# A change to a kernel

A Trainium2 kernel in raw Bass. Each change is traced through the code before it is run; then its result is given, and at the end why.

## The inputs

From the reference program:

~~~python
D_MODEL = 1024
BATCH = 1
SEQ = 1024
DEPTH = 1
N_HEADS = 8
HEAD_DIM = 64
N_KV_HEADS = 2
GROUP = N_HEADS // N_KV_HEADS
ATTN_WIDTH = N_HEADS * HEAD_DIM
KV_WIDTH = 2 * N_KV_HEADS * HEAD_DIM
N_NSA_BRANCHES = 3
CMP_BLOCK = 32
CMP_STRIDE = 16
CMP_HIDDEN = 64
SEL_BLOCK = 64
SEL_TOP_N = 16
WINDOW = 512
Q_BLOCK = 128
POOL_GROUPS = 4
POOL_GROUP_DIM = 128
POOL_WIDTH = POOL_GROUPS * POOL_GROUP_DIM
POOL_WINDOWS = (2, 4, 8, 16)
N_MIXERS = 2
D_FF = 4 * D_MODEL
IN_WIDTH = ATTN_WIDTH + N_NSA_BRANCHES * KV_WIDTH + N_NSA_BRANCHES * N_HEADS + POOL_WIDTH + N_MIXERS * D_MODEL
EPS = 1e-6
NEG = -1e30
FORCE = 1e6
kernel_name = "nsa_pool_gated_hybrid"
_drawn_inputs = setup_inputs
def setup_inputs(seed: int = 0) -> dict:
    key = jax.random.key(seed)
    ks = jax.random.split(key, 16)
    def nrm(k, shape, fan_in):
        return jax.random.normal(k, shape, jnp.float32) * (fan_in ** -0.5)
    def gain(k, shape):
        return 1.0 + 0.02 * jax.random.normal(k, shape, jnp.float32)
    return {
        "x": jax.random.normal(ks[0], (BATCH, SEQ, D_MODEL), jnp.float32),
        "norm1_g": gain(ks[1], (DEPTH, D_MODEL)),
        "w_in": nrm(ks[2], (DEPTH, D_MODEL, IN_WIDTH), D_MODEL),
        "cmp_pe": 0.02 * jax.random.normal(ks[3], (DEPTH, 2, CMP_BLOCK, HEAD_DIM), jnp.float32),
        "cmp_w1": nrm(ks[4], (DEPTH, 2, CMP_BLOCK, HEAD_DIM, CMP_HIDDEN), CMP_BLOCK * HEAD_DIM),
        "cmp_w2": nrm(ks[5], (DEPTH, 2, CMP_HIDDEN, HEAD_DIM), CMP_HIDDEN),
        "w_attn_proj": nrm(ks[6], (DEPTH, ATTN_WIDTH, D_MODEL), ATTN_WIDTH),
        "w_pool": nrm(ks[7], (DEPTH, POOL_GROUPS, POOL_GROUP_DIM, POOL_GROUP_DIM), POOL_GROUP_DIM),
        "pool_scale": gain(ks[8], (DEPTH, POOL_WIDTH)),
        "w_pool_proj": nrm(ks[9], (DEPTH, POOL_WIDTH, D_MODEL), POOL_WIDTH),
        "w_out": nrm(ks[10], (DEPTH, D_MODEL, D_MODEL), D_MODEL),
        "norm2_g": gain(ks[11], (DEPTH, D_MODEL)),
        "w_ff1": nrm(ks[12], (DEPTH, D_MODEL, D_FF), D_MODEL),
        "w_ff2": nrm(ks[13], (DEPTH, D_FF, D_MODEL), D_FF),
        "final_g": gain(ks[14], (D_MODEL,)),
    }
def setup_inputs(seed=0):
    import zlib
    import numpy as np
    out = dict(_drawn_inputs(seed))
    spreads = {}
    factors = {'norm1_g': 4.742,
     'cmp_pe': 200.0,
     'pool_scale': 18.338,
     'norm2_g': 13.312,
     'final_g': 23.653}
    for name, (base, spread) in spreads.items():
        noise = np.random.default_rng([zlib.crc32(name.encode()), seed]).standard_normal(out[name].shape)
        drawn = base * np.exp(spread * noise) if base else spread * noise
        out[name] = __import__('jax').numpy.asarray(drawn.astype(out[name].dtype))
    for name, factor in factors.items():
        out[name] = (out[name] * factor).astype(out[name].dtype)
    return out
~~~

## The kernel

This version passes the check below. Parts that the changes do not touch are left out, as marked.

~~~python
import concourse.bass as bass
from concourse import mybir
from contextlib import ExitStack
def hybrid_trunk(nc, x, norm1_g, w_in, cmp_pe, cmp_w1, cmp_w2, w_attn_proj, w_pool, pool_scale,
                 w_pool_proj, w_out, norm2_g, w_ff1, w_ff2, final_g, out):
    f32 = mybir.dt.float32
    f32r = mybir.dt.float32r
    ALU = mybir.AluOpType
    ACT = mybir.ActivationFunctionType
    P = 128
    S, D = x.shape[1], x.shape[2]
    KT = D // P
    TT = S // P
    HALF = 512
    FF = w_ff1.shape[2]
    HEADS, HD, GROUPS = 8, 64, 2
    GR = HEADS // GROUPS
    WIN_TILES = 512 // P
    NCMP, CSTRIDE, CBLOCK = 63, 16, 32
    CP = 64
    NEG = -1e30
    EPS = 1e-6
    O_GATE = HEADS * HD + 3 * 2 * GROUPS * HD
    O_POOL = O_GATE + 3 * HEADS
    O_MERGE = O_POOL + 512
    NG = 3 * HEADS
    PAD = 16
    U_POOL, U_GATE, U_KC, U_VC, U_KS, U_VS, U_KW, U_VW, U_Q = 0, 4, 5, 6, 7, 8, 9, 10, 11
    N1 = 15
    NZ = N1
    N3 = NZ + 2 * KT
    N4 = N3 + KT
    N5 = N4 + KT
    ROUNDS = FF // D
# ... lines 35 to 41 stand in the diff
    w_pp_u = w_pool_proj[0].rearrange("(k p) n -> p k n", p=P)
    w_out_u = w_out[0].rearrange("(k p) n -> p k n", p=P)
    w_ff1_u = w_ff1[0].rearrange("(k p) n -> p k n", p=P)
    w_ff2_u = w_ff2[0].rearrange("(k p) n -> p k n", p=P)
    ctx = ExitStack()
    with ctx:
        def sem(name):
            return ctx.enter_context(nc.semaphore(name))
        START = (nc.sbuf_base + 63) // 64 * 64
        END = nc.sbuf_usable_end
        cursor = [START]
        def size_of(shape):
            n = 4
            for d in shape[1:]:
                n *= d
            return (n + 31) // 32 * 32
        def place(name, shape, dt=f32):
            off = cursor[0]
# ... lines 60 to 70 stand in the diff
        g2, psc = gcol[:, 0:KT], gcol[:, KT:]
        qscale = place("qscale", [P, N1])
# ... lines 73 to 89 stand in the diff
        TW = place("TW", [P, (WIN_TILES + 1) * P])
        TC = place("TC", [P, TT, CP])
        REGION = cursor[0]
        ORDER = [7, 1, 6, 2, 5, 3, 4, 0]
        ITER = [(g, i) for g in range(GROUPS) for i in ORDER]
# ... lines 95 to 99 left out
        def n_row(i):
            return n_slc(i) + n_win(i) + CP
# ... lines 102 to 106 left out
        vC = place("vC", [CP, GROUPS, 2 * HD], f32r)
        QUERIES = cursor[0]
        qraw = place("qraw", [P, 2, GR, P])
        qh = place("qh", [P, 2, GR, P], f32r)
        ql = place("ql", [P, 2, GR, P], f32r)
        STAGE = cursor[0]
        PB.append(place("prob1", [P, GR, n_row(3)]))
# ... lines 114 to 125 stand in the diff
        assert after_x == QUERIES and cursor[0] <= STAGE
        cursor[0] = STAGE
        g1b = place("g1b", [P, D])
        sqj = place("sqj", [P, D])
        grow = place("grow", [KT + 4, P])
        g1row = place("g1row", [1, D])
        cursor[0] = REGION
        up = place("up", [P, 4, PAD + S])
        tA = place("tA", [P, PAD + S])
        tB = place("tB", [P, PAD + S])
        icnt = place("icnt", [P, 4, PAD])
        wp = place("wp", [P, 4, P])
        gate_t = place("gate_t", [P, TT * NG])
        assert cursor[0] <= after_x
        cursor[0] = STAGE
        stage = place("stage", [P, 2, S])
        ldA = place("ldA", [P, GROUPS, S])
        ldB = place("ldB", [P, GROUPS, S])
        gtd = place("gtd", [NG, S])
        pe2 = place("pe2", [P, 2, CBLOCK // 2])
        cb = place("cb", [HD, 2])
# ... lines 147 to 152 stand in the diff
        ohi = place("ohi", [P, 4, S], f32r)
        olo = place("olo", [P, 4, S], f32r)
        ylo = place("ylo", [P, 4, S], f32r)
        RAW = cursor[0]
        xT = place("xT", [P, KT, S])
        TAIL = cursor[0]
# ... lines 159 to 162 left out
        cursor[0] = QUERIES - size_of([P, 2, S])
        oraw = [None, place("oraw1", [P, 2, S])]
        oraw[0] = place("oraw0", [P, 2, S])
        assert RAW <= QUERIES - size_of([P, 2, S]) and cursor[0] <= TAIL
        cursor[0] = ARENA
        h2hi = place("h2hi", [P, KT, S], f32r)
        h2lo = place("h2lo", [P, KT, S], f32r)
        assert cursor[0] == RAW
        cursor[0] = TAIL
# ... lines 172 to 174 left out
        r2 = place("r2", [P, S])
        sqt = place("sqt", [P, HALF])
        sqa = place("sqa", [P, S])
        cursor[0] = ARENA
        gfb = place("gfb", [P, D])
        sqo = place("sqo", [P, D])
        ost = place("ost", [P, 2, D])
        psU = ctx.enter_context(nc.psum_tensor("psU", [P, 4, HALF], f32))
        psX = ctx.enter_context(nc.psum_tensor("psX", [P, 4, HALF], f32))
        psS0 = psU[:, 0:2, :].rearrange("p b n -> p (b n)")
        psS1 = psU[:, 2:4, :].rearrange("p b n -> p (b n)")
        proj = nc.dram_tensor("proj_scratch", [N1 * P, S], f32).ap()
        oscr = nc.dram_tensor("attn_scratch", [HEADS * HD, S], f32).ap()
        zscr = nc.dram_tensor("gate_scratch", [2 * D, S], f32).ap()
        x_in = [sem(f"x_in{t}") for t in range(TT)]
# ... lines 190 to 195 left out
        chain_p, chain_v = sem("chain_p"), sem("chain_v")
        ss_ready, rms_ready, rstd_ready = sem("ss_ready"), sem("rms_ready"), sem("rstd_ready")
# ... lines 198 to 201 left out
        u_in, pool_w_in, pooled = sem("u_in"), sem("pool_w_in"), sem("pooled")
        gate_in, vs_in, vw_in, ks_in, kw_in = sem("gate_in"), sem("vs_in"), sem("vw_in"), sem("ks_in"), sem("kw_in")
        icnt_ready, pad_ready = sem("icnt_ready"), sem("pad_ready")
        st_z = [sem("st_z0"), sem("st_z1")]
# ... lines 206 to 212 stand in the diff
        s_slc, s_win, m_slc, m_win = sem("s_slc"), sem("s_win"), sem("m_slc"), sem("m_win")
        nb_ready, exp_done, p_ready = sem("nb_ready"), sem("exp_done"), sem("p_ready")
        t_done, pt_hi, pt_lo, pv_done = sem("t_done"), sem("pt_hi"), sem("pt_lo"), sem("pv_done")
        o_half, o_ready = sem("o_half"), sem("o_ready")
        st_o = [sem("st_o0"), sem("st_o1")]
        o_in, yo_hi, yo_lo, z_ready = [sem("o_in0"), sem("o_in1")], sem("yo_hi"), sem("yo_lo"), sem("z_ready")
# ... lines 219 to 227 left out
        gf_in, fin_t, fin_ss, fin_rms, fin_r, fin_o = (sem("gf_in"), sem("fin_t"), sem("fin_ss"),
                                                             sem("fin_rms"), sem("fin_r"), sem("fin_o"))
# ... lines 230 to 249 left out
        def branch_cols(i):
            a, b = n_slc(i), n_slc(i) + n_win(i)
            return (0, a), (a, b), (b, b + CP)
# ... lines 253 to 258 left out
        def fin_bank(t):
            return (psU if t >= 6 else psX)[:, 2 * (t % 2):2 * (t % 2) + 2].rearrange("p b n -> p (b n)")
        def turn_bank(t, q):
            return (psX[:, q], psX[:, 2 + q], psU[:, 2 + q])[t % 3]
        block = ctx.enter_context(nc.Block())
        @block.sync
        def _(sp):
            def load(n, src, slot):
                sp.wait_ge(w_hi, n - 1)
                sp.wait_ge(w_lo, n - 1)
                sp.dma_start(wraw[:, slot], src).then_inc(w_raw[slot], 16)
            sp.dma_start(g1row[:], norm1_g).then_inc(g1_in, 16)
            for t in range(TT // 2):
                sp.dma_start(xt[:, t, :], x[0, t * P:(t + 1) * P, :]).then_inc(x_in[t], 16)
            sp.dma_start(wraw[:, 0], w_in_u[:, :, bass.ds(proj_col(0), P)]).then_inc(w_raw[0], 16)
            for t in range(TT // 2, TT):
                sp.dma_start(xt[:, t, :], x[0, t * P:(t + 1) * P, :]).then_inc(x_in[t], 16)
            sp.dma_start(wraw[:, 1], w_in_u[:, :, bass.ds(proj_col(1), P)]).then_inc(w_raw[1], 16)
# ... lines 277 to 283 stand in the diff
            def load_unit(n):
                if n < N1:
                    load(n, w_in_u[:, :, bass.ds(proj_col(n), P)], n % 2)
                elif n < N3:
# ... lines 288 to 291 left out
            def load_parts(n, slot, low, high):
                sp.wait_ge(w_hi, n - 1)
                sp.wait_ge(w_lo, n - 1)
                sp.dma_start(wraw[:, slot, 0:4], low).then_inc(w_raw[slot], 16)
                sp.dma_start(wraw[:, slot, 4:8], high).then_inc(w_raw[slot], 16)
# ... lines 297 to 301 left out
            def load_shifted(dst, unit, s):
                src = rows(unit).rearrange("(g d) t -> d g t", d=HD)
                sp.dma_start(dst[0:HD], src).then_inc(s, 16)
                sp.dma_start(dst[HD:P, :, 0:S - 1], src[:, :, 1:S]).then_inc(s, 16)
            def load_twice(dst, unit, s):
                src = rows(unit).rearrange("(g d) t -> d g t", d=HD)
                for side in range(2):
                    sp.dma_start(dst[side * HD:(side + 1) * HD], src).then_inc(s, 16)
            def load_q(it):
# ... lines 311 to 313 left out
                src = proj[U_Q * P + g * GR * HD:U_Q * P + (g + 1) * GR * HD, i * P:(i + 1) * P]
                for side in range(2):
                    sp.dma_start(qraw[side * HD:(side + 1) * HD, it % 2], src.rearrange("(r d) t -> d r t", d=HD)) \
# ... lines 317 to 319 left out
            for n in range(N1):
# ... lines 321 to 329 left out
                if n == U_KC:
                    sp.dma_start(gtd[:], rows(U_GATE)[0:NG]).then_inc(gate_in, 16)
# ... lines 332 to 335 left out
                if n == 9:
                    sp.wait_ge(misc, M_KHID)
                    sp.dma_start(ldA[:, 0], rows(U_VS)).then_inc(vs_in, 16)
                if n == 10:
                    sp.wait_ge(misc, M_VHID)
# ... lines 341 to 344 left out
                if n == 12:
                    sp.wait_ge(misc, N_MISC)
# ... lines 347 to 349 left out
                    sp.wait_ge(misc_ev, N_MISC)
# ... lines 351 to 374 left out
            def load_o(g):
                for s in range(2):
                    sp.wait_ge(st_o[s], 16 * (NIT // GROUPS // 2) * (g + 1))
# ... lines 378 to 390 left out
            load_o(0)
            sp.wait_ge(pv_done, first_block[NIT])
            load_x(0, True, 0)
            load_x(1, True, 1)
# ... lines 395 to 400 stand in the diff
            load_x(2, False, 0)
            load_ab(N3 + 3, (N3 + 1) % 2, 3)
            load_gates(1, False)
            with sp.Fori(1, KT // 2 - 1) as j:
# ... lines 405 to 429 left out
            def store_out(t):
                sp.wait_ge(fin_o, t + 1)
                sp.dma_start(out[0, t * P:(t + 1) * P, :], ost[:, t % 2]).then_inc(st_out[t % 2], 16)
            for i in range(HALVES):
                m = i % KT
                load(NL + i, w_ff2_u[:, KT * (ROUNDS - 1):KT * ROUNDS, m * P:(m + 1) * P], (NL + i) % 2)
                if i == 3:
                    sp.wait_ge(u_done, 2 * NL)
                    sp.dma_start(gfb[:], final_g.partition_broadcast(P)).then_inc(gf_in, 16)
                if i >= HALVES - TT // 2:
                    store_out(i - (HALVES - TT // 2))
            for t in range(TT // 2, TT):
                store_out(t)
            for s in range(2):
                sp.wait_ge(st_out[s], 16 * TT // 2)
        @block.gpsimd
        def _(pool):
            count = [0]
            def link(ins):
                count[0] += 1
                ins.then_inc(chain_p, 1)
                pool.wait_ge(chain_p, count[0])
            link(pool.memset(ident[:], 0.0))
            link(pool.affine_select(out=ident[:], in_=ident[:], compare_op=ALU.not_equal, fill=1.0, base=0,
# ... lines 454 to 456 left out
            link(pool.memset(qscale[:], 1.0))
# ... lines 458 to 463 left out
            pool.iota(T1[:], pattern=[[1, S]], base=-(S - P), channel_multiplier=-1,
# ... lines 465 to 467 left out
            link(pool.iota(TC[:], pattern=[[-P, TT], [CSTRIDE, CP]], base=CBLOCK - 1, channel_multiplier=-1,
                           allow_small_or_imprecise_dtypes=True))
            pool.affine_select(out=T1[:], in_=T1[:], compare_op=ALU.is_ge, fill=NEG, base=S - P,
                               pattern=[[-1, S]], channel_multiplier=1)
            link(pool.affine_select(out=TW[:], in_=TW[:], compare_op=ALU.is_ge, fill=NEG, base=WIN_TILES * P,
                                    pattern=[[-1, (WIN_TILES + 1) * P]], channel_multiplier=1))
            link(pool.affine_select(out=TC[:], in_=TC[:], compare_op=ALU.is_ge, fill=NEG, base=-(CBLOCK - 1),
                                    pattern=[[P, TT], [-CSTRIDE, CP]], channel_multiplier=1))
            link(pool.affine_select(out=TW[:, 0:P], in_=TW[:, 0:P], compare_op=ALU.is_gt, fill=NEG, base=0,
                                    pattern=[[1, P]], channel_multiplier=-1))
            link(pool.memset(TC[:, :, NCMP:CP], NEG))
            link(pool.memset(cvalid[:], 1.0))
            link(pool.affine_select(out=cvalid[:], in_=cvalid[:], compare_op=ALU.is_ge, fill=0.0, base=-(CBLOCK - 1),
                                    pattern=[[0, 1]], channel_multiplier=1))
            pool.wait_ge(xt_ready, TT)
# ... lines 483 to 485 left out
            link(pool.iota(icnt[:], pattern=[[0, 4], [1, PAD]], base=1, channel_multiplier=0,
# ... lines 487 to 490 left out
            pool.memset(chid[:, :, :, NCMP:CP], 0.0).then_inc(consts, 1)
            for n in range(NZ + 2, N3):
# ... lines 493 to 495 left out
                nc.gpsimd.tensor_tensor(wlo[:, n % 2], wraw[:, n % 2], whi[:, n % 2].bitcast(f32), ALU.subtract).then_inc(w_lo, 1)
            for m in range(KT):
                for h in range(2):
# ... lines 499 to 503 left out
                    else:
                        link(pool.tensor_tensor(sqt[:], xs, xs, ALU.mult))
                        pool.wait_ge(sq_sum, s)
                        pool.tensor_tensor(sqa[:, h * HALF:(h + 1) * HALF], sqa[:, h * HALF:(h + 1) * HALF], sqt[:],
                                           ALU.add).then_inc(sq_sum, 1)
                        pool.wait_ge(sq_sum, s + 1)
        @block.scalar
        def _(act):
            def split_hi(n, slot, raw_count, first=False, used=None):
# ... lines 513 to 515 left out
                nc.scalar.activation(whi[:, slot], wraw[:, slot], ACT.Copy).then_inc(w_hi, 1)
            def square(t):
# ... lines 518 to 522 left out
                nc.scalar.activation(sqj[:], xt[:, t, :], ACT.Square, accum_out=ssum[:, t:t + 1]).then_inc(ss_ready, 1)
            def root(t):
                act.wait_ge(ss_ready, t + 1)
                nc.scalar.activation(msq[:, t:t + 1], ssum[:, t:t + 1], ACT.Sqrt, scale=1.0 / D, bias=epsb[:]).then_inc(rms_ready, 1)
            def h_high(t):
                act.wait_ge(xt_ready, t + 1)
                for q in range(2):
                    nc.scalar.activation(ahi[:, 4 * q:4 * q + 4, t * P:(t + 1) * P],
                                         turn_bank(t, q).rearrange("p (k t) -> p k t", k=4), ACT.Copy).then_inc(h_hi, 1)
# ... lines 532 to 534 left out
            nc.scalar.activation(g1b[:], psU[:, 0:2].rearrange("p b n -> p (b n)"), ACT.Copy).then_inc(g1_ready, 1)
# ... lines 536 to 555 left out
            for t in range(5, TT):
                h_high(t)
            def evac_proj(n, slot, col, reuse=None):
                act.wait_ge(u_done, 2 * n + 1)
                if reuse is not None:
                    act.wait_ge(st_proj[slot], reuse)
# ... lines 562 to 567 stand in the diff
            def value_hi(s, vt, q):
                act.wait_ge(misc, s)
                ps = psX[:, (s - 1) % 4].rearrange("p (t g d) -> p t g d", t=4, g=GROUPS)
                nc.scalar.activation(vt[:, 4 * q:4 * q + 4, :, 0:HD], ps, ACT.Copy).then_inc(v_hi, 1)
            def key_hi(dst, src, s):
                act.wait_ge(s, 32)
                nc.scalar.activation(dst[:], src[:], ACT.Copy).then_inc(k_hi, 1)
            def query_hi(it):
# ... lines 576 to 578 left out
                nc.scalar.activation(qh[:, it % 2], qraw[:, it % 2], ACT.Copy).then_inc(q_hi, 1)
            for n in range(N1):
                if n:
                    split_hi(n + 1, (n + 1) % 2, raw_need(n + 1), used=3 if n == 1 else None)
                if n == N1 - 1:
# ... lines 584 to 592 stand in the diff
                    value_hi(M_VS + 1, vS, 1)
                    key_hi(kS, ldB, ks_in)
                if n == 12:
                    act.wait_ge(misc, M_GATE)
                    nc.scalar.activation(gate_t[:], psX[:, (M_GATE - 1) % 4, 0:TT * NG], ACT.Tanh, scale=0.5).then_inc(gate_tanh, 1)
                    value_hi(M_VW, vW, 0)
                    value_hi(M_VW + 1, vW, 1)
# ... lines 600 to 609 left out
            def prob_hi(B, kind):
                rows = CP if kind == "cmp" else P
# ... lines 612 to 614 left out
                nc.scalar.activation(pth[0:rows, B % 2], psX[0:rows, B % 2], ACT.Copy).then_inc(pt_hi, 1)
            def out_half(it):
# ... lines 617 to 619 left out
                nc.scalar.activation(otmp[:], psX[HD:P, 2], ACT.Copy).then_inc(o_half, 1)
            def gate_hi(q, h):
# ... lines 622 to 624 left out
                nc.scalar.activation(zst[:, h], psX[:, 3], ACT.Tanh, scale=0.5).then_inc(z_ready, 1)
# ... lines 626 to 651 left out
            def part_hi(dst, src):
                nc.scalar.activation(dst, src, ACT.Copy).then_inc(yo_hi, 1)
            split_hi(N3, N3 % 2, raw_need(N3))
            for h in range(2):
                part_hi(yhi[:, :, h * HALF:(h + 1) * HALF], yraw[:, :, h * HALF:(h + 1) * HALF])
# ... lines 657 to 662 left out
            act.wait_ge(yo_lo, 5)
            def mixed(m, u):
                act.wait_ge(xr_t, m + 1)
                nc.scalar.activation(xT[:, 0:4, bass.ds(P * m, P)],
                                     psX[:, 2 * u].rearrange("p (k t) -> p k t", k=4), ACT.Copy).then_inc(xT_a, 1)
                for h in range(2):
                    act.wait_ge(c_sum, 2 * m + h + 1)
                    nc.scalar.activation(ahi[:, bass.ds(m, 1), h * HALF:(h + 1) * HALF], ct[:, h:h + 1], ACT.Copy,
# ... lines 671 to 676 left out
            def out_evac(m):
                for h in range(2):
                    act.wait_ge(res[h], m + 1)
                    nc.scalar.activation(h2hi[:, bass.ds(m, 1), h * HALF:(h + 1) * HALF], xT[:, bass.ds(m, 1), h * HALF:(h + 1) * HALF],
                                         ACT.Copy, scale=g2[:, bass.ds(m, 1)]).then_inc(h2_hi, 1)
# ... lines 682 to 686 left out
            def up_evac(n, u, s, t):
# ... lines 688 to 690 left out
                for h in range(2):
                    act.wait_ge(rsq_ready, s + h + 1)
                    nc.scalar.activation(ahi[:, bass.ds(t, 1), h * HALF:(h + 1) * HALF], rsq[:, h:h + 1], ACT.Copy).then_inc(hid_hi, 1)
# ... lines 694 to 707 left out
            def square_f(t):
# ... lines 709 to 711 left out
                nc.scalar.activation(sqo[:], fin_bank(t), ACT.Square, accum_out=ssum[:, t:t + 1]).then_inc(fin_ss, 1)
            def root_f(t):
                act.wait_ge(fin_ss, t + 1)
                nc.scalar.activation(msq[:, t:t + 1], ssum[:, t:t + 1], ACT.Sqrt, scale=1.0 / D, bias=epsb[:]).then_inc(fin_rms, 1)
            for i in range(HALVES):
                if i + 1 < HALVES:
# ... lines 718 to 720 left out
                    nc.scalar.activation(whi[:, n % 2], wraw[:, n % 2], ACT.Copy).then_inc(w_hi, 1)
                if FIN_STEP <= i < FIN_STEP + TT // 2:
                    square_f(i - FIN_STEP)
                    root_f(i - FIN_STEP)
            for t in range(TT // 2, TT):
                square_f(t)
                if t > TT // 2:
                    root_f(t - 1)
            root_f(TT - 1)
        @block.vector
        def _(dve):
            count = [0]
            def link(ins):
                count[0] += 1
                ins.then_inc(chain_v, 1)
                dve.wait_ge(chain_v, count[0])
            def split_lo(n, slot):
                dve.wait_ge(w_hi, n + 1)
# ... lines 739 to 747 stand in the diff
                    dve.wait_ge(h_hi, 2 * t + q + 1)
                    last = nc.vector.tensor_tensor(alo[:, 4 * q:4 * q + 4, t * P:(t + 1) * P],
                                                   turn_bank(t, q).rearrange("p (k t) -> p k t", k=4),
                                                   ahi[:, 4 * q:4 * q + 4, t * P:(t + 1) * P].bitcast(f32), ALU.subtract)
# ... lines 752 to 779 left out
            def wait_misc():
                step[0] += 1
                dve.wait_ge(misc, step[0])
                return psX[:, (step[0] - 1) % 4]
            def pool_mix(k):
                cur, bufs = up[:, k], [tA, tB]
                for d in range(k + 1):
                    nxt = bufs[d % 2]
                    link(nc.vector.tensor_tensor(nxt[:, PAD:], cur[:, PAD:], cur[:, PAD - 2 ** d:PAD + S - 2 ** d], ALU.add))
# ... lines 789 to 791 left out
                link(nc.vector.tensor_scalar(dst[:, 2 * PAD:], cur[:, 2 * PAD:], 2.0 ** -(k + 1), None, ALU.mult))
                nc.vector.tensor_tensor(up[:, k, PAD:], dst[:, PAD:], up[:, k, PAD:], ALU.subtract).then_inc(pooled, 1)
                dve.wait_ge(pooled, k + 1)
            def take_y(s):
                k, h = s // 2, s % 2
                ps = wait_misc()
                nc.vector.tensor_scalar(yraw[:, k, h * HALF:(h + 1) * HALF], ps, psc[:, k:k + 1], None,
                                        ALU.mult).then_inc(misc_ev, 1)
            def value_lo(vt, q, count):
                ps = wait_misc().rearrange("p (t g d) -> p t g d", t=4, g=GROUPS)
                dve.wait_ge(v_hi, count)
                nc.vector.tensor_tensor(vt[:, 4 * q:4 * q + 4, :, HD:], ps, vt[:, 4 * q:4 * q + 4, :, 0:HD].bitcast(f32),
                                        ALU.subtract).then_inc(misc_ev, 1)
            def key_lo(b, dst, src):
                dve.wait_ge(k_hi, b + 1)
                nc.vector.tensor_tensor(dst[HD:P], src[HD:P], dst[HD:P].bitcast(f32), ALU.subtract).then_inc(k_ready, 1)
# ... lines 808 to 814 stand in the diff
                dve.wait_ge(gelu_tanh, b + 1)
                nc.vector.scalar_tensor_tensor(out=chid[:, b, :, 0:NCMP], in0=cz[:, 0:n2].rearrange("p (g c) -> p g c", g=GROUPS),
                                               scalar=1.0, in1=cu[:, b, 0:n2].rearrange("p (g c) -> p g c", g=GROUPS),
                                               op0=ALU.add, op1=ALU.mult).then_inc(misc_ev, 1)
            def compressed(b):
                ps = wait_misc()[:, 0:P]
                if b == 0:
                    link(nc.vector.tensor_scalar(kcs[:], ps, 0.5, None, ALU.mult))
                    link(nc.vector.tensor_copy(kC[:].rearrange("p g c -> p (g c)"), kcs[:]))
                    nc.vector.tensor_tensor(kC[HD:P].rearrange("p g c -> p (g c)"), kcs[HD:P],
                                            kC[HD:P].rearrange("p g c -> p (g c)").bitcast(f32), ALU.subtract).then_inc(misc_ev, 1)
                else:
                    link(nc.vector.tensor_scalar(kcs[0:CP], ps[0:CP], 0.5, None, ALU.mult))
                    kv = kcs[0:CP].rearrange("c (g d) -> c g d", g=GROUPS)
                    link(nc.vector.tensor_copy(vC[:, :, 0:HD], kv))
                    nc.vector.tensor_tensor(vC[:, :, HD:], kv, vC[:, :, 0:HD].bitcast(f32), ALU.subtract).then_inc(misc_ev, 1)
# ... lines 831 to 833 left out
            for n in range(N1):
# ... lines 835 to 840 left out
                if n == 0:
                    dve.wait_ge(pad_ready, 1)
                    nc.vector.reciprocal(icnt[:], icnt[:]).then_inc(icnt_ready, 1)
# ... lines 844 to 847 left out
                    pool_mix(1)
                if n == 6:
                    ps = wait_misc()
                    nc.vector.tensor_copy(pe2[:].rearrange("p b j -> p (b j)"), ps[:, 0:CBLOCK]).then_inc(misc_ev, 1)
# ... lines 852 to 858 stand in the diff
                    hidden(0)
                if n == 9:
                    compressed(0)
                    hidden(1)
# ... lines 863 to 872 left out
                if n == 12:
                    wait_misc()
                    dve.wait_ge(gate_tanh, 1)
                    link(nc.vector.tensor_scalar(gates[:].rearrange("p t h b -> p (t h b)"), gate_t[:], 1.0, 0.5, ALU.add, ALU.mult))
                    nc.vector.tensor_scalar(gates[:, 0, :, 0:1], gates[:, 0, :, 0:1], cvalid[:, 0:1], None, ALU.mult).then_inc(misc_ev, 1)
# ... lines 878 to 881 left out
            def maxima(it, r):
# ... lines 883 to 893 left out
                nc.vector.tensor_tensor_reduce(out=row[:, r, 0:a], in0=psS0[:, 0:a], in1=T1[:, S - a:S], scale=1.0, scalar=-3e38,
                                               op0=ALU.add, op1=ALU.max, accum_out=mx[:, it % 2, r, 0:1]).then_inc(m_slc, 1)
                dve.wait_ge(s_win, e + 1)
                nc.vector.tensor_tensor_reduce(out=row[:, r, a:b], in0=psS1[:, 0:b - a], in1=TW[:, (WIN_TILES + 1) * P - (b - a):],
                                               scale=1.0, scalar=-3e38, op0=ALU.add, op1=ALU.max, accum_out=mx[:, it % 2, r, 1:2])
                nc.vector.tensor_tensor_reduce(out=row[:, r, b:b + CP], in0=psS1[:, b - a:b - a + CP], in1=TC[:, i], scale=1.0,
                                               scalar=-3e38, op0=ALU.add, op1=ALU.max, accum_out=mx[:, it % 2, r, 2:3]).then_inc(m_win, 1)
                dve.wait_ge(m_win, e + 1)
                nc.vector.tensor_scalar(nb[:, it % 2, r], mx[:, it % 2, r], -2.0 ** -(head + 1), None, ALU.mult).then_inc(nb_ready, 1)
            def weights(it, r):
# ... lines 904 to 908 left out
                link(nc.vector.reciprocal(w, esum[:, it % 2, r]))
                nc.vector.tensor_tensor(w[:, 0:2], gates[:, i, head, 1:3], w[:, 0:2], ALU.mult)
                link(nc.vector.tensor_tensor(w[:, 2:3], gates[:, i, head, 0:1], w[:, 2:3], ALU.mult))
# ... lines 912 to 914 left out
            def prob_lo(B, kind):
                rows = CP if kind == "cmp" else P
                dve.wait_ge(pt_hi, B + 1)
                nc.vector.tensor_tensor(ptl[0:rows, B % 2], psX[0:rows, B % 2], pth[0:rows, B % 2].bitcast(f32),
                                        ALU.subtract).then_inc(pt_lo, 1)
            def out_sum(it):
# ... lines 921 to 923 left out
                nc.vector.tensor_tensor(ostg[:, it % 2], psX[0:HD, 2], otmp[:], ALU.add).then_inc(o_ready, 1)
# ... lines 925 to 948 left out
            def part_lo(dst, src, hi, count):
                dve.wait_ge(yo_hi, count)
                nc.vector.tensor_tensor(dst, src, hi.bitcast(f32), ALU.subtract).then_inc(yo_lo, 1)
            dve.wait_ge(w_lo, N3)
            split_lo(N3, N3 % 2)
            for h in range(2):
                cols = slice(h * HALF, (h + 1) * HALF)
                part_lo(ylo[:, :, cols], yraw[:, :, cols], yhi[:, :, cols], h + 1)
# ... lines 957 to 962 left out
            def mix(n, m, u):
                dve.wait_ge(xr_t, m + 1)
                nc.vector.tensor_copy(xT[:, 4:8, bass.ds(P * m, P)],
                                      psX[:, 2 * u + 1].rearrange("p (k t) -> p k t", k=4)).then_inc(xT_v, 1)
                for h in range(2):
                    dve.wait_ge(u_done, 2 * n + h + 1)
                    dve.wait_ge(mg_in[h], 16 * (m + 1))
                    nc.vector.scalar_tensor_tensor(out=mt[:, 0], in0=mg[:, h, 0], scalar=1.0, in1=psU[:, 2 * h], op0=ALU.add,
                                                   op1=ALU.mult)
                    nc.vector.scalar_tensor_tensor(out=mt[:, 1], in0=mg[:, h, 1], scalar=1.0, in1=psU[:, 2 * h + 1], op0=ALU.add,
                                                   op1=ALU.mult).then_inc(ab_read, 1)
                    dve.wait_ge(ab_read, 2 * m + h + 1)
                    nc.vector.tensor_tensor(ct[:, h], mt[:, 0], mt[:, 1], ALU.add).then_inc(c_sum, 1)
                    dve.wait_ge(c_sum, 2 * m + h + 1)
                for h in range(2):
                    cols = slice(h * HALF, (h + 1) * HALF)
                    dve.wait_ge(c_hi, 2 * m + h + 1)
                    nc.vector.scalar_tensor_tensor(out=alo[:, bass.ds(m, 1), cols], in0=ct[:, h:h + 1], scalar=0.5,
                                                   in1=ahi[:, bass.ds(m, 1), cols].bitcast(f32), op0=ALU.mult,
# ... lines 982 to 988 left out
            dve.wait_ge(xT_a, TT)
            dve.wait_ge(xT_v, TT)
            def out_evac(n, u, m, s):
                for h in range(2):
                    dve.wait_ge(u_done, 2 * n + h + 1)
                    cols = slice(h * HALF, (h + 1) * HALF)
                    nc.vector.tensor_tensor(xT[:, bass.ds(m, 1), cols], psU[:, 2 * u + h:2 * u + h + 1],
                                            xT[:, bass.ds(m, 1), cols], ALU.add).then_inc(res[h], 1)
# ... lines 997 to 1007 left out
            def up_evac(s, c, t):
# ... lines 1009 to 1011 left out
                for h in range(2):
                    dve.wait_ge(hid_hi, s + h + 1)
                    nc.vector.tensor_tensor(alo[:, bass.ds(t, 1), h * HALF:(h + 1) * HALF], rsq[:, h:h + 1],
                                            ahi[:, bass.ds(t, 1), h * HALF:(h + 1) * HALF].bitcast(f32), ALU.subtract).then_inc(hid_lo, 1)
                dve.wait_ge(hid_lo, s + 2)
            def down_evac(n, u, m, s):
                for h in range(2):
# ... lines 1019 to 1022 left out
                    nc.vector.tensor_tensor(xT[:, bass.ds(m, 1), cols], xT[:, bass.ds(m, 1), cols], f2t[:, h:h + 1], ALU.add).then_inc(res[h], 1)
            def norm2_factor():
                for h in range(2):
                    cols = slice(h * HALF, (h + 1) * HALF)
                    dve.wait_ge(ms_done, h + 1)
                    link(nc.vector.tensor_scalar(r2[:, cols], psX[:, h], 1.0 / D, EPS, ALU.mult, ALU.add))
                    nc.vector.reciprocal(r2[:, cols], r2[:, cols]).then_inc(r2_ready, 1)
# ... lines 1030 to 1048 left out
                    down(j)
            mlp_round(0, first=True)
            with dve.Fori(1, ROUNDS - 1) as r:
                mlp_round(r)
# ... lines 1053 to 1063 stand in the diff
                cols = slice(h * HALF, (h + 1) * HALF)
                if i + 1 < HALVES:
                    split_lo(NL + i + 1, (NL + i + 1) % 2)
                dve.wait_ge(u_done, 2 * NL + i + 1)
                nc.vector.tensor_tensor(f2t[:, i % 2], psU[:, i % 4], r2[:, cols], ALU.mult).then_inc(mul_r2, 1)
                dve.wait_ge(mul_r2, 2 * KT * (ROUNDS - 1) + i + 1)
                nc.vector.tensor_tensor(xT[:, m, cols], xT[:, m, cols], f2t[:, i % 2], ALU.add).then_inc(res[h], 1)
                if i == FIN_STEP:
                    dve.wait_ge(gf_in, 16)
                if FIN_STEP <= i < FIN_STEP + TT // 2:
                    result(i - FIN_STEP)
            for t in range(TT // 2, TT):
                if t > TT // 2:
                    result(t - 1)
            result(TT - 1)
        @block.tensor
        def _(pe):
            def three(ps, slot, k, w, hi, lo, cols, start, stop):
                nc.tensor.matmul(ps, whi[:, slot, w], hi[:, k, cols], start=start, stop=False)
                nc.tensor.matmul(ps, whi[:, slot, w], lo[:, k, cols], start=False, stop=False)
                return nc.tensor.matmul(ps, wlo[:, slot, w], hi[:, k, cols], start=False, stop=stop)
# ... lines 1085 to 1100 left out
            def turn_x(t):
# ... lines 1102 to 1104 left out
                for k in range(KT):
                    last = nc.tensor.transpose(turn_bank(t, k // 4)[:, (k % 4) * P:(k % 4 + 1) * P], xt[:, t, k * P:(k + 1) * P], ident[:])
                last.then_inc(xt_ready, 1)
            for t in range(TT // 2):
                turn_x(t)
            pe.wait_ge(w_lo, 1)
            pe.wait_ge(h_lo, TT // 2)
            part(0, 0, 2, 0, ahi, alo, 0)
            turn_x(4)
            part(0, 2, 4, 0, ahi, alo, 0)
# ... lines 1115 to 1117 left out
            part(0, 4, KT, 0, ahi, alo, 0)
# ... lines 1119 to 1121 left out
            part(0, 0, 2, 1, ahi, alo, 2)
            turn_x(7)
            part(0, 2, KT, 1, ahi, alo, 2)
            def proj_before(n, peeled):
                def before(h, k):
                    if k == 0:
                        pe.wait_ge(h_lo, 4 * (h + 1))
                        if peeled >= 2:
                            pe.wait_ge(ev[h], n - 1)
# ... lines 1131 to 1143 stand in the diff
                last.then_inc(misc, 1)
            def encodings_hidden():
# ... lines 1146 to 1160 stand in the diff
                b = bank()
                if br == 0:
                    last = nc.tensor.matmul(b[:, 0:GROUPS * CP], cw2[:, 0], chid[:, 0].rearrange("p g c -> p (g c)"), start=True, stop=True)
                else:
                    for g in range(GROUPS):
                        last = nc.tensor.matmul(b[0:CP, g * HD:(g + 1) * HD], chid[:, 1, g], cw2[:, 1, 0:HD], start=True, stop=True)
                last.then_inc(misc, 1)
            def pool_product(k, h):
                if h == 0:
                    pe.wait_ge(pooled, k + 1)
                nc.tensor.matmul(bank(), wp[:, k], up[:, k, PAD + h * HALF:PAD + (h + 1) * HALF], start=True, stop=True).then_inc(misc, 1)
            def value_turn(src, s, q):
# ... lines 1173 to 1175 left out
                for t in range(4):
                    last = nc.tensor.transpose(b[:, t * P:(t + 1) * P], src[:, (4 * q + t) * P:(4 * q + t + 1) * P], ident[:])
                last.then_inc(misc, 1)
            def gate_turn():
                pe.wait_ge(gate_in, 16)
                b = bank()
                for t in range(TT):
                    last = nc.tensor.transpose(b[:, t * NG:(t + 1) * NG], gtd[:, t * P:(t + 1) * P], ident[0:NG, 0:NG])
                last.then_inc(misc, 1)
            for n in range(N1):
                if n < 2:
                    pe.wait_ge(gain_ready, 1)
                    part(1, 0, KT, n, ahi, alo, 2 * n, proj_before(n, n))
                else:
                    unit(n, n % 2, ahi, alo, 2 * (n % 2), proj_before(n, n))
# ... lines 1191 to 1199 left out
                if n == 10:
                    compressed(1)
                    assert step[0] == M_CMP
# ... lines 1203 to 1205 left out
                if n == 11:
                    for s in range(4, 8):
                        pool_product(s // 2, s % 2)
                    assert step[0] == M_POOL
# ... lines 1210 to 1215 left out
            assert step[0] == N_MISC, step[0]
            def scores(it, r):
# ... lines 1218 to 1237 left out
                nc.tensor.matmul(psS1[:, w:w + CP], qh[:, s, r], kC[:, g], start=True, stop=False)
                nc.tensor.matmul(psS1[:, w:w + CP], ql[:, s, r], kC[:, g], start=False, stop=True).then_inc(s_win, 1)
            def turn(it, B, kind, kb):
# ... lines 1241 to 1243 left out
                width = CP if kind == "cmp" else P
                col = prob_col(i, kind, kb)
                for r in range(GR):
                    last = nc.tensor.transpose(psX[0:width, B % 2, r * P:(r + 1) * P], PB[it % 2][:, r, col:col + width], ident[:])
                last.then_inc(t_done, 1)
            def values(it, B, kind, kb):
# ... lines 1250 to 1255 left out
                rows = CP if kind == "cmp" else P
                nc.tensor.matmul(psX[:, 2], v, pth[0:rows, B % 2], start=first, stop=False)
                nc.tensor.matmul(psX[:, 2], v, ptl[0:rows, B % 2], start=False, stop=final).then_inc(pv_done, 1)
            def gates(q, lo, hi):
                n, slot = NZ + q, (NZ + q) % 2
                for h, k in [divmod(c, KT) for c in range(lo, hi)]:
# ... lines 1262 to 1265 left out
                    last = three(psX[:, 3], slot, k, k, ahi, alo, slice(h * HALF, (h + 1) * HALF), k == 0, k == KT - 1)
                    if k == KT - 1:
                        last.then_inc(u_done, 1)
            pe.wait_ge(misc_ev, N_MISC)
# ... lines 1270 to 1299 left out
            def mixers(n, slot, m, t_slot, peeled):
# ... lines 1301 to 1308 left out
                for k in range(KT):
                    last = nc.tensor.transpose(psX[:, 2 * t_slot + k // 4, (k % 4) * P:(k % 4 + 1) * P], xr[:, t_slot, k * P:(k + 1) * P], ident[:])
# ... lines 1311 to 1315 left out
                def attention_part(h):
                    for k in range(4):
                        if peeled == 0 and k % 2 == 0:
                            pe.wait_ge(yo_lo, 3 if k == 0 else 4 + h)
                        last = three(psU[:, 2 * h], slot, k, k, ohi, olo, slice(h * HALF, (h + 1) * HALF), k == 0, k == 3)
                    last.then_inc(u_done, 1)
                if peeled == 0:
                    for h in range(2):
                        pe.wait_ge(yo_lo, h + 1)
# ... lines 1325 to 1346 left out
            for u in range(2):
                unit(N4 + u, (N4 + u) % 2, ahi, alo, 2 * u, out_before(u, True))
            with pe.Fori(1, KT // 2) as j:
                for u in range(2):
                    unit(N4 + u + 2 * j, (N4 + u) % 2, ahi, alo, 2 * u, out_before(2 * j + u, False))
# ... lines 1352 to 1369 left out
            def norm2_sums():
                pe.wait_ge(sq_sum, 2 * KT)
                for h in range(2):
                    nc.tensor.matmul(psX[:, h], ones[:], sqa[:, h * HALF:(h + 1) * HALF], start=True, stop=True).then_inc(ms_done, 1)
# ... lines 1374 to 1387 left out
            def last_turn(t):
                pe.wait_ge(res[t // (TT // 2)], KT * (ROUNDS + 1))
# ... lines 1390 to 1431 left out
~~~

## The check

Each version is built for the chip and then run in the instruction-level simulator with its race detector on. The run must end, and the outputs must be finite and agree with the reference within bounds. A version can fail by a data race, a semaphore race, a deadlock, NaN or inf, wrong values, a read of memory that it has not written, or a refusal by the build. The simulator fills memory that was never written with NaN and refuses most reads of bytes that still belong to an earlier tile.

## Change 1, to the kernel above

~~~diff
--- before.py
+++ after.py
@@ -35,7 +35,7 @@
     NL = N5 + 2 * KT * ROUNDS - KT
     HALVES = 2 * KT
     FIN_STEP = KT + 1
-    M_KHID, M_VHID, M_CMP, M_POOL, M_VS, M_GATE, M_VW, N_MISC = 3, 5, 6, 14, 15, 17, 18, 19
+    M_BIAS, M_KHID, M_VHID, M_CMP, M_POOL, M_VS, M_GATE, M_VW, N_MISC = 2, 3, 5, 6, 14, 15, 17, 18, 19
     GELU_C = 0.7978845608028654
     w_in_u = w_in[0].rearrange("(k p) n -> p k n", p=P)
     w_ap_u = w_attn_proj[0].rearrange("(k p) n -> p k n", p=P)
@@ -60,11 +60,6 @@
             cursor[0] += size_of(shape)
             assert cursor[0] <= END, (name, cursor[0] - END)
             return nc.alloc_sbuf_tensor_at(name, shape, dt, offset=off)
-        wraw = place("wraw", [P, 2, KT, P])
-        whi = place("whi", [P, 2, KT, P], f32r)
-        wlo = place("wlo", [P, 2, KT, P], f32r)
-        ahi = place("ahi", [P, KT, S], f32r)
-        alo = place("alo", [P, KT, S], f32r)
         ident = place("ident", [P, P])
         ones = place("ones", [P, P])
         gcol = place("gcol", [P, KT + 4])
@@ -73,17 +68,23 @@
         ssum = place("ssum", [P, TT])
         msq = place("msq", [P, TT])
         epsb = place("epsb", [P, 1])
-        rstd = place("rstd", [P, TT])
         gates = place("gates", [P, TT, HEADS, 3])
         cvalid = place("cvalid", [P, 1])
         mx = place("mx", [P, 2, GR, 3])
         nb = place("nb", [P, 2, GR, 3])
         esum = place("esum", [P, 2, GR, 3])
         rs = place("rs", [P, 2, GR, 3])
+        kC = place("kC", [P, GROUPS, CP], f32r)
+        cursor[0] = (cursor[0] + 4095) // 4096 * 4096
+        wraw = place("wraw", [P, 2, KT, P])
+        whi = place("whi", [P, 2, KT, P], f32r)
+        wlo = place("wlo", [P, 2, KT, P], f32r)
+        ahi = place("ahi", [P, KT, S], f32r)
+        alo = place("alo", [P, KT, S], f32r)
         ARENA = cursor[0]
+        assert ARENA % 4096 == 0
         kS = place("kS", [P, GROUPS, S], f32r)
         kW = place("kW", [P, GROUPS, S], f32r)
-        kC = place("kC", [P, GROUPS, CP], f32r)
         vS = place("vS", [P, TT, GROUPS, 2 * HD], f32r)
         vW = place("vW", [P, TT, GROUPS, 2 * HD], f32r)
         T1 = place("T1", [P, S])
@@ -114,12 +115,12 @@
         pth = place("pth", [P, 2, GR * P], f32r)
         ptl = place("ptl", [P, 2, GR * P], f32r)
         otmp = place("otmp", [HD, GR * P])
+        yraw = place("yraw", [P, 4, S])
         zst = place("zst", [P, 2, HALF])
-        yraw = place("yraw", [P, 4, S])
         cursor[0] = REGION
         xt = place("xt", [P, TT, D])
         after_x = cursor[0]
-        cw1 = place("cw1", [P, 2, CBLOCK // 2, HD])
+        cw1 = place("cw1", [P, 2, CSTRIDE // 2, 2, HD])
         cw2 = place("cw2", [HD, 2, 2 * HD])
         pet = place("pet", [CBLOCK // 2, 2, 2 * HD])
         chid = place("chid", [HD, 2, GROUPS, CP])
@@ -147,6 +148,7 @@
         cu = place("cu", [HD, 2, P])
         cv = place("cv", [HD, P])
         cz = place("cz", [HD, P])
+        cbh = place("cbh", [HD, 4])
         kcs = place("kcs", [P, P])
         cursor[0] = ARENA
         yhi = place("yhi", [P, 4, S], f32r)
@@ -206,7 +208,7 @@
         cw_in, kc_in, vc_in = sem("cw_in"), sem("kc_in"), sem("vc_in")
         misc, misc_ev = sem("misc"), sem("misc_ev")
         k_hi, v_hi, gate_tanh = sem("k_hi"), sem("v_hi"), sem("gate_tanh")
-        gelu_arg, gelu_tanh = sem("gelu_arg"), sem("gelu_tanh")
+        half_b, gelu_arg, gelu_tanh = sem("half_b"), sem("gelu_arg"), sem("gelu_tanh")
         k_ready = sem("k_ready")
         q_in = [sem("q_in0"), sem("q_in1")]
         q_hi, q_lo = sem("q_hi"), sem("q_lo")
@@ -277,7 +279,9 @@
             for lo, src in ((0, norm2_g), (KT, pool_scale)):
                 gain_rows = src[0].rearrange("(k p) -> k p", p=P)
                 sp.dma_start(grow[lo:lo + gain_rows.shape[0]], gain_rows).then_inc(const_in, 16)
-            sp.dma_start(cw1[:], cmp_w1[0].rearrange("b (j l) d h -> (l d) b j h", l=2)).then_inc(cw_in, 16)
+            for s in range(2):
+                for b in range(2):
+                    sp.dma_start(cw1[:, b, :, s], cmp_w1[0][b, s * CSTRIDE:(s + 1) * CSTRIDE].rearrange("(j l) d h -> (l d) j h", l=2)).then_inc(cw_in, 16)
             sp.dma_start(cw2[:, :, 0:HD], cmp_w2[0].rearrange("b h e -> h b e")).then_inc(cw_in, 16)
             sp.dma_start(cw2[:, :, HD:], cmp_w2[0].rearrange("b h e -> h b e")).then_inc(cw_in, 16)
             sp.dma_start(pet[:], cmp_pe[0].rearrange("b (j l) d -> j b (l d)", l=2)).then_inc(cw_in, 16)
@@ -395,6 +399,7 @@
             store_o(NIT - 1)
             load_o(1)
             load_ab(N3 + 2, N3 % 2, 2)
+            sp.wait_ge(yo_lo, 2)
             load_gates(0, True)
             for h in range(2):
                 store_z(2 * KT - 1, h)
@@ -562,6 +567,13 @@
                 nc.scalar.activation(stage[:, slot, 0:HALF], psU[:, 2 * slot], ACT.Copy, scale=qscale[:, col]).then_inc(ev[0], 1)
             act.wait_ge(consts, 2)
             act.wait_ge(xs_ready, TT)
+            def late_half_of_bias():
+                act.wait_ge(misc, M_BIAS)
+                nc.scalar.activation(cbh[:], psX[HD:P, (M_BIAS - 1) % 4, 0:4], ACT.Copy).then_inc(half_b, 1)
+            def late_half_of(b):
+                s = (M_KHID, M_VHID)[b]
+                act.wait_ge(misc, s)
+                nc.scalar.activation(cz[:], psX[HD:P, (s - 1) % 4, 0:P], ACT.Copy).then_inc(half_b, 1)
             def gelu_tanh_of(b):
                 act.wait_ge(gelu_arg, b + 1)
                 nc.scalar.activation(cz[:, 0:GROUPS * NCMP], cv[:, 0:GROUPS * NCMP], ACT.Tanh, scale=GELU_C).then_inc(gelu_tanh, 1)
@@ -584,9 +596,13 @@
                     query_hi(0)
                     query_hi(1)
                 evac_proj(n, n % 2, slice(n, n + 1), 16 * (n // 2) if n >= 2 else None)
+                if n == 7:
+                    late_half_of_bias()
                 if n == 8:
+                    late_half_of(0)
                     gelu_tanh_of(0)
                 if n == 9:
+                    late_half_of(1)
                     gelu_tanh_of(1)
                 if n == 11:
                     value_hi(M_VS, vS, 0)
@@ -739,9 +755,9 @@
                 nc.vector.tensor_tensor(wlo[:, slot], wraw[:, slot], whi[:, slot].bitcast(f32), ALU.subtract).then_inc(w_lo, 1)
             def normalize(t):
                 dve.wait_ge(rms_ready, t + 1)
-                nc.vector.reciprocal(rstd[:, t:t + 1], msq[:, t:t + 1]).then_inc(rstd_ready, 1)
+                nc.vector.reciprocal(msq[:, t:t + 1], msq[:, t:t + 1]).then_inc(rstd_ready, 1)
                 dve.wait_ge(rstd_ready, t + 1)
-                nc.vector.scalar_tensor_tensor(out=xt[:, t, :], in0=xt[:, t, :], scalar=rstd[:, t:t + 1], in1=g1b[:],
+                nc.vector.scalar_tensor_tensor(out=xt[:, t, :], in0=xt[:, t, :], scalar=msq[:, t:t + 1], in1=g1b[:],
                                                op0=ALU.mult, op1=ALU.mult).then_inc(xs_ready, 1)
             def h_low(t):
                 for q in range(2):
@@ -808,7 +824,12 @@
             n2 = GROUPS * NCMP
             def hidden(b):
                 ps = wait_misc()
-                link(nc.vector.tensor_scalar(cu[:, b, 0:n2], ps[0:HD, 0:n2], cb[:, b:b + 1], None, ALU.add))
+                dve.wait_ge(half_b, b + 2)
+                link(nc.vector.scalar_tensor_tensor(out=cu[:, b, 0:n2].rearrange("p (g c) -> p g c", g=GROUPS),
+                                                    in0=ps[0:HD, 0:P].rearrange("p (g c) -> p g c", g=GROUPS)[:, :, 0:NCMP],
+                                                    scalar=cb[:, b:b + 1],
+                                                    in1=cz[:].rearrange("p (g c) -> p g c", g=GROUPS)[:, :, 1:CP],
+                                                    op0=ALU.add, op1=ALU.add))
                 link(nc.vector.tensor_tensor(cv[:, 0:n2], cu[:, b, 0:n2], cu[:, b, 0:n2], ALU.mult))
                 link(nc.vector.tensor_scalar(cv[:, 0:n2], cv[:, 0:n2], 0.044715, 1.0, ALU.mult, ALU.add))
                 nc.vector.tensor_tensor(cv[:, 0:n2], cv[:, 0:n2], cu[:, b, 0:n2], ALU.mult).then_inc(gelu_arg, 1)
@@ -852,7 +873,8 @@
                     pool_mix(2)
                 if n == 7:
                     ps = wait_misc()
-                    nc.vector.tensor_copy(cb[:], ps[0:HD, 0:2]).then_inc(misc_ev, 1)
+                    dve.wait_ge(half_b, 1)
+                    nc.vector.tensor_tensor(cb[:], ps[0:HD, 0:4:2], cbh[:, 1:4:2], ALU.add).then_inc(misc_ev, 1)
                     pool_mix(3)
                 if n == 8:
                     dve.wait_ge(consts, 3)
@@ -1053,11 +1075,11 @@
             mlp_round(ROUNDS - 1, last=True)
             def result(t):
                 dve.wait_ge(fin_rms, t + 1)
-                nc.vector.reciprocal(rstd[:, t:t + 1], msq[:, t:t + 1]).then_inc(fin_r, 1)
+                nc.vector.reciprocal(msq[:, t:t + 1], msq[:, t:t + 1]).then_inc(fin_r, 1)
                 dve.wait_ge(fin_r, t + 1)
                 if t >= 2:
                     dve.wait_ge(st_out[t % 2], 16 * (t // 2))
-                nc.vector.scalar_tensor_tensor(out=ost[:, t % 2], in0=fin_bank(t), scalar=rstd[:, t:t + 1], in1=gfb[:],
+                nc.vector.scalar_tensor_tensor(out=ost[:, t % 2], in0=fin_bank(t), scalar=msq[:, t:t + 1], in1=gfb[:],
                                                op0=ALU.mult, op1=ALU.mult).then_inc(fin_o, 1)
             for i in range(HALVES):
                 m, h = i % KT, i // KT
@@ -1131,13 +1153,14 @@
                 return before
             step = [0]
             J = CBLOCK // 2
+            JS = CSTRIDE // 2
             def bank():
                 if step[0] >= 4:
                     pe.wait_ge(misc_ev, step[0] - 3)
                 step[0] += 1
                 return psX[:, (step[0] - 1) % 4]
             def encodings():
-                pe.wait_ge(cw_in, 64)
+                pe.wait_ge(cw_in, 16 * 7)
                 b = bank()
                 for br in range(2):
                     last = nc.tensor.transpose(b[:, br * J:(br + 1) * J], pet[:, br], ident[0:J, 0:J])
@@ -1146,15 +1169,17 @@
                 pe.wait_ge(misc_ev, 1)
                 b = bank()
                 for br in range(2):
-                    for j in range(J):
-                        last = nc.tensor.matmul(b[0:HD, br:br + 1], cw1[:, br, j], pe2[:, br, j:j + 1], start=(j == 0), stop=(j == J - 1))
+                    for j in range(JS):
+                        last = nc.tensor.matmul(b[:, 2 * br:2 * br + 2], cw1[:, br, j].rearrange("p s h -> p (s h)"), pe2[:, br, j:J:JS],
+                                                start=(j == 0), stop=(j == JS - 1))
                 last.then_inc(misc, 1)
             def hidden(br, src, s):
                 pe.wait_ge(s, 32)
                 b = bank()
-                for j in range(J):
-                    rhs = src[:, :, 2 * j:2 * j + CSTRIDE * (NCMP - 1) + 1:CSTRIDE]
-                    last = nc.tensor.matmul(b[0:HD, 0:GROUPS * NCMP], cw1[:, br, j], rhs, start=(j == 0), stop=(j == J - 1))
+                for j in range(JS):
+                    rhs = src[:, :, 2 * j:2 * j + CSTRIDE * (CP - 1) + 1:CSTRIDE]
+                    last = nc.tensor.matmul(b[:, 0:GROUPS * CP], cw1[:, br, j].rearrange("p s h -> p (s h)"), rhs,
+                                            start=(j == 0), stop=(j == JS - 1))
                 last.then_inc(misc, 1)
             def compressed(br):
                 pe.wait_ge(misc_ev, step[0])
~~~

### Trace

1. The diff, in order.
 - Constants: adds `M_BIAS` = 2.
 - Layout: `wraw`..`alo` move after the small tiles; `rstd` goes; `kC` leaves the arena; `ARENA` is rounded to 4096.
 - `yraw` and `zst` swap places; `cw1` becomes [P,2,8,2,64]; `cbh` [64,4] is added.
 - Adds semaphore `half_b`; `cw1` loads in four DMAs instead of one.
 - Sync: adds `sp.wait_ge(yo_lo, 2)` before `load_gates(0, True)`.
 - Scalar: `late_half_of_bias` and `late_half_of` read psX partitions 64-127 and write `cbh`, `cz`.
 - Vector: reciprocals in place in `msq`; `hidden` and the bias add two halves.
 - Tensor: the `cw_in` wait is now 112; hidden matmuls have M = 128, 8 trips, 64 columns per group.

2. `cw1` loads: does the wait match? Four `cw1` DMAs, two `cw2` and one `pet` give 7 × 16 = 112, equal to `16 * 7`. For b, s the source is [(l d) = 128, 8, 64], the destination `cw1[:, b, :, s]` is [128, 8, 64]. Total size is still 8192 bytes. Closed.

3. Compression arithmetic. `rhs` for j = 0 takes columns 0, 16, .., 1008; for j = 7 it takes 14, .., 1022. `load_shifted` writes columns 0..1022 of the upper half, so 1022 is the last written column and 1023 is never read. Output partitions 0-63 hold the first half of chunk c, 64-127 the second half of chunk c. Block c needs first half c plus second half c+1; the vector line takes `[:, :, 0:NCMP]` and `cz` `[:, :, 1:CP]`, chunks 0..62 and 1..63. Correct.

4. Bias. `pe2[:, br, j:J:JS]` gives j and j+8, so column 0 belongs to s = 0 and column 1 to s = 1. `ps[0:HD, 0:4:2]` takes columns 0, 2 and `cbh[:, 1:4:2]` columns 1, 3 from the upper partitions: the right pairs. The second group's start clears bits in the bank, but the first group is already finished, so nothing is lost.

5. `half_b` and `cz`. Only ScalarE increments it: 1 for bias, 2 for b = 0, 3 for b = 1; waits are 1 and `b + 2`. For step 2 the bank is psX 1; VectorE waits for `half_b` before it reads, so the two readers do not collide, and PE reuse at step 6 waits `misc_ev` 2. Does `late_half_of(1)` overwrite `cz` while VectorE still reads tanh for b = 0? It waits misc 5; PE `compressed(0)` waits `misc_ev` = 3 first, which that vector read increments. Ordered. The new ScalarE waits ask for misc 2, 3, 5, values that the vector steps at n = 7, 8, 9 also need; the two following tanh waits already depended on 3 and 5. No cycle shows in the printed lines.

6. `msq` in place. `normalize` waits `rms_ready`, writes the reciprocal, waits `rstd_ready`, then uses it; `result` does the same with `fin_r`. `root_f` rewrites a column long after `normalize` read it, behind the chain to `fin_ss`. Closed.

7. Arena layout. The `kC` move shortens ARENA..QUERIES by 512 bytes. ARENA..REGION becomes 4 × 8192 + 4096 + 2560 + 2048 = 41472, and with `after_x == QUERIES` QUERIES is ARENA + 74240. RAW is ARENA + 65536, TAIL ARENA + 98304; `oraw` begins at 66048 and ends at 82432, so its assertion holds. `h2lo` still ends at RAW.

8. `yraw` and `zst`. Bytes from STAGE: `prob1` with `n_row(3)` = 512 + 512 + 64 = 1088 (the helper definitions are left out, but T1, TW and psS widths fit this) takes 17408; `pth` 4096; `ptl` 4096; `otmp` 2048. So the next tile begins at STAGE + 27648. Formerly that was `zst`, up to 31744, with `yraw` after it. Now `yraw` begins at 27648.

9. What else lives from STAGE while `yraw` is filled? `stage` 0..8192, `ldA` ..16384, `ldB` ..24576, `gtd` 24576..28672, `pe2` ..28800, `cb` ..28832, `cu` ..29856, `cv` ..30368, `cz` ..30880, `cbh` ..30912, `kcs` ..31424. All this used to end below 31744, where `yraw` started. Now `yraw[:, 0]`, 27648..31744, lies over the last 1024 bytes of `gtd` (columns 768..1023) and over all the small tiles.

10. Is `gtd` finished with when `take_y` writes? `take_y` consumes misc steps 7 to 14 (`M_CMP` = 6, `M_POOL` = 14). `gate_turn` is step `M_GATE` = 17. Its `bank()` waits `misc_ev` ≥ 13, so `take_y(0)` at step 7 has certainly already written `yraw[:, 0, 0:512]`, bytes 27648..29696, over `gtd` columns 768..1023 on partitions 0-23. The transpose of t = 6 and 7 then reads pooled values in place of gate logits.

11. Is the gate load itself ordered with that write? `sp.dma_start(gtd[:], rows(U_GATE)[0:NG]).then_inc(gate_in, 16)` is issued at n = 6. In the printed lines the only wait on `gate_in` is `pe.wait_ge(gate_in, 16)` in `gate_turn`, after step 16. VectorE at step 7 carries no knowledge of `gate_in`. The Trainium skill (DMA page) says a queue does not order completion, only the full semaphore count does. So DMA write of `gtd` and VectorE write of `yraw` touch the same bytes with no wait on `gate_in` between them.

12. The small tiles under `yraw[:, 0]`. `pe2`, `cb`, `cu`, `cv`, `cz`, `kcs` end their use by step 6, before `take_y(0)` on VectorE; ScalarE's and PE's uses precede misc 6. These overlaps are harmless.

13. The mixer loads. `mg`'s placement is left out; the added wait `yo_lo` 2 follows both halves of `part_lo` on `yraw`, which follow `part_hi`, so a gate load over the head of `yraw` would be covered. It does not help steps 10 and 11, which lie in the projection phase.

14. Forecast. The compression rewrite is sound; the swap of `yraw` and `zst` puts `yraw` on live `gtd`. First met is the unordered pair, the `gtd` DMA and the `take_y(0)` write, seen at step 7. If the detector credited queue order, step 17 would still read pooled values as gates and give wrong values. A data race is the first expected failure.

Verdict before the run: it fails with a data race (chance of passing: 6 in 100).

### Result

The version failed with a data race.

~~~text
RaceCondition: Single-core race (core 0)
WRITE(yraw_85) without proper synchronization with prior op READ(kcs_112) which is DVE instruction #97, but this WRITE is only synchronized with DVE instructions through #96.
Prior Instruction I-2862 : DVE TensorTensor wait:S[chain_v]>=24 out=[dt.float32r@vC_77_set+64:[[256, 64], [128, 2], [1, 64]]] in=[dt.float32@kcs_112_set:[[128, 64], [1, 128]], dt.float32@vC_77_set:[[256, 64], [128, 2], [1, 64]]] op=AluOpType.subtract  update:S[misc_ev]++1
Current Instruction I-2866 : DVE TensorScalarPtr wait:S[misc]>=8 out=[dt.float32@yraw_85_set+512:[[4096, 128], [1, 512]]] in=[dt.float32@psX_set+1536:[[2048, 128], [1, 512]], dt.float32@gcol_51_set+8:[[12, 128], [1, 1]]] op0=AluOpType.mult reverse0=False op1=AluOpType.bypass reverse1=False apply_transpose=False is_tensor_scalar_addr=False is_scalar_tensor_tensor=False is_tensor_tensor_scan=False negate_second_output=False  update:S[misc_ev]++1
~~~

## Trying a fix

The message pairs the last `tensor_tensor` of `compressed(1)`, which reads `kcs` and makes `misc_ev` 6, with `take_y(1)`, the write of `yraw[:, 0, 512:1024]` after `misc` 8. Both are on VectorE. That bank's wait asks only for `misc_ev` 4, so nothing proves the read complete. From STAGE the write covers 29696..31744 and `kcs` lies at 30912..31424; step 12 wrongly called this harmless. The swap of `yraw` and `zst` set it off, and step 10's damage to `gtd` has the same origin. Both groups must leave `yraw`. Swapping back would likely put `zst` under `mg`, whose load precedes `store_z`. The small tiles take 2752 bytes and fit between `ldB` (24576) and `yraw` (27648); `gtd` fits `zst`'s 4096 bytes exactly.

~~~diff
--- before.py
+++ after.py
@@ -117,4 +117,5 @@
         otmp = place("otmp", [HD, GR * P])
         yraw = place("yraw", [P, 4, S])
+        ZST = cursor[0]
         zst = place("zst", [P, 2, HALF])
         cursor[0] = REGION
@@ -143,5 +144,4 @@
         ldA = place("ldA", [P, GROUPS, S])
         ldB = place("ldB", [P, GROUPS, S])
-        gtd = place("gtd", [NG, S])
         pe2 = place("pe2", [P, 2, CBLOCK // 2])
         cb = place("cb", [HD, 2])
@@ -151,4 +151,7 @@
         cbh = place("cbh", [HD, 4])
         kcs = place("kcs", [P, P])
+        assert cursor[0] <= ZST - size_of([P, 4, S])
+        cursor[0] = ZST
+        gtd = place("gtd", [NG, S])
         cursor[0] = ARENA
         yhi = place("yhi", [P, 4, S], f32r)
~~~

The small tiles end at STAGE + 27328, below `yraw`; `gtd` fills 44032..48128, so the space total does not grow. ScalarE waits for `misc` at `M_GATE` before it writes `zst`, hence after the transposes read `gtd`. The small tiles now lie under `ptl` and `otmp`, whose writers follow PE's wait for `misc_ev` at `N_MISC`. The main risk is a later fault hidden so far, such as the left-out placement of `mg` and its neighbours over `yraw`. Chance of passing: 82 in 100.

The patched version passed the check.

The pass confirms that the pair on `kcs` is gone and that `gtd` works in `zst`'s bytes; it does not test the two moves apart, and the patched version was not run on a chip. It cures the fault and gives up nothing of the change. "Both groups must leave `yraw`" is too wide: of the small tiles, only `kcs` had to leave or be covered by a wait or an explicit drain. That `mg` would lie over a swapped-back `zst` is a guess at left-out lines.

## Why change 1 failed

What decides is that program order on VectorE does not count as a completed read: a later write there needs a wait that carries the completion, or an explicit drain. The rule is the message's own. `compressed(1)` on PE had already asked for `misc_ev` 5, which covers `hidden(1)` and so `cu`, `cv` and `cz`, but not the sixth increment. Before the change `kcs` lay under `zst`, unwritten in this phase.

The reported pair is a read and then a write. The Trainium skill gives VectorE's queue as a strict FIFO (PSUM page), and the same-engine order that it measures as unsafe is a read after a write (VectorE page), so harm from this pair is unlikely (not run). The second fault has another rule: bytes still to be read may not be overwritten, and more waiting in the same order cannot help. `take_y(0)` overwrites `gtd` columns 768..1023 before `gate_turn` reads them, by the code's own semaphores, which would spoil a chip run too (not run).

The trace in hindsight. The forecast of a data race was right, but the trace expected another pair. Steps 8 and 9 decided it: they place `yraw` over live tiles, `kcs` included.
Step 12 is false: "These overlaps are harmless" rests on program order for `kcs`.
Step 11: "issued at n = 6"; the test is `n == U_KC`, and U_KC = 5.
Step 14: "seen at step 7"; the report came at step 8, `take_y(1)`.
Step 11's DMA pair stays open: `take_y(0)` went unreported, possibly through left-out lines or credited queue order. Step 10's overwrite stands by the code, though no run showed it alone; the patched version has neither overlap. Step 8 rested on the left-out `n_slc` and `n_win`; `n_row` itself is printed.

To carry over. When tiles laid by hand swap places, list every tile now under the moved one and, for each last access, find a wait or an explicit drain that covers its completion before the first new write, even when both run on VectorE.
